# A change to a kernel

A Trainium2 kernel in raw Bass. Each change is traced through the code before it is run; then its result is given, and at the end why.

## The inputs

From the reference program:

~~~python
D_MODEL = 1024
BATCH = 1
SEQ = 1024
DEPTH = 1
D_MIX = D_MODEL
D_HGRN = D_MIX // 2
D_CONV = D_MIX - D_HGRN
HGRN_HEAD_DIM = 128
HGRN_HEADS = D_HGRN // HGRN_HEAD_DIM
CHUNK = 64
CONV_WIDTH = 31
CONV_PAD = CONV_WIDTH // 2
N_IN = 5 * D_HGRN + 2 * D_CONV
PEER_HEADS = 8
PEER_KEYS = 128
PEER_EXPERTS = PEER_KEYS * PEER_KEYS
PEER_TOPK = 16
PEER_DKEY = 256
PEER_HALF = PEER_DKEY // 2
PEER_BLOCK = 128
EPS = 1e-6
kernel_name = 'hgrn2_conformer_peer_hybrid_encoder'
_drawn_inputs = setup_inputs
def setup_inputs(seed: int = 0) -> dict:
    key = jax.random.key(seed)
    ks = jax.random.split(key, 24)
    nrm = jax.random.normal
    f32 = jnp.float32
    Dm = D_MODEL
    return {
        'x': nrm(ks[0], (BATCH, SEQ, Dm), f32),
        'c': nrm(ks[1], (BATCH, Dm), f32),
        'ada_w': nrm(ks[2], (DEPTH, Dm, 6 * Dm), f32) * (0.5 * Dm ** -0.5),
        'ada_b': nrm(ks[3], (DEPTH, 6 * Dm), f32) * 0.02,
        'norm_mix_g': 1.0 + 0.05 * nrm(ks[4], (DEPTH, Dm), f32),
        'w_in': nrm(ks[5], (DEPTH, Dm, N_IN), f32) * Dm ** -0.5,
        'lb_gamma_fwd': 0.1 * nrm(ks[6], (DEPTH + 1, D_HGRN), f32),
        'lb_gamma_bwd': 0.1 * nrm(ks[7], (DEPTH + 1, D_HGRN), f32),
        'hgrn_norm_g': 1.0 + 0.05 * nrm(ks[8], (DEPTH, D_HGRN), f32),
        'conv_w': nrm(ks[9], (DEPTH, CONV_WIDTH, D_CONV), f32) * CONV_WIDTH ** -0.5,
        'conv_b': 0.02 * nrm(ks[10], (DEPTH, D_CONV), f32),
        'conv_ln_g': 1.0 + 0.05 * nrm(ks[11], (DEPTH, D_CONV), f32),
        'conv_ln_b': 0.02 * nrm(ks[12], (DEPTH, D_CONV), f32),
        'w_out': nrm(ks[13], (DEPTH, D_MIX, Dm), f32) * D_MIX ** -0.5,
        'norm_ffn_g': 1.0 + 0.05 * nrm(ks[14], (DEPTH, Dm), f32),
        'peer_wq': nrm(ks[15], (DEPTH, Dm, PEER_HEADS * PEER_DKEY), f32) * Dm ** -0.5,
        'peer_keys1': nrm(ks[16], (DEPTH, PEER_KEYS, PEER_HALF), f32) * PEER_HALF ** -0.5,
        'peer_keys2': nrm(ks[17], (DEPTH, PEER_KEYS, PEER_HALF), f32) * PEER_HALF ** -0.5,
        'peer_u': nrm(ks[18], (DEPTH, PEER_EXPERTS, Dm), f32) * Dm ** -0.5,
        'peer_v': nrm(ks[19], (DEPTH, PEER_EXPERTS, Dm), f32),
        'final_ada_w': nrm(ks[20], (Dm, 2 * Dm), f32) * (0.5 * Dm ** -0.5),
        'final_ada_b': 0.02 * nrm(ks[21], (2 * Dm,), f32),
        'final_norm_g': 1.0 + 0.05 * nrm(ks[22], (Dm,), f32),
    }
def setup_inputs(seed=0):
    import zlib
    import numpy as np
    out = dict(_drawn_inputs(seed))
    spreads = {}
    factors = {'norm_mix_g': 2.798,
     'lb_gamma_fwd': 8.0,
     'lb_gamma_bwd': 8.0,
     'hgrn_norm_g': 3.813,
     'conv_b': 16.163,
     'conv_ln_g': 11.946,
     'conv_ln_b': 29.683,
     'norm_ffn_g': 3.073}
    for name, (base, spread) in spreads.items():
        noise = np.random.default_rng([zlib.crc32(name.encode()), seed]).standard_normal(out[name].shape)
        drawn = base * np.exp(spread * noise) if base else spread * noise
        out[name] = __import__('jax').numpy.asarray(drawn.astype(out[name].dtype))
    for name, factor in factors.items():
        out[name] = (out[name] * factor).astype(out[name].dtype)
    return out
~~~

## The kernel

This version passes the check below. Parts that the changes do not touch are left out, as marked.

~~~python
from contextlib import ExitStack
import numpy as np
import concourse.bass as bass
from concourse import mybir
F32 = mybir.dt.float32
BF16 = mybir.dt.bfloat16
F32R = mybir.dt.float32r
U32 = mybir.dt.uint32
I32 = mybir.dt.int32
ALU = mybir.AluOpType
ACT = mybir.ActivationFunctionType
AX = mybir.AxisListType
P = 128
T = 1024
D = 1024
DC = D // P
HALF = 512
# ... lines 18 to 45 left out
KB = 1024
BASE = 16512
R0 = BASE
F0 = BASE + 128 * KB
C0 = F0 + 72 * KB
# ... lines 51 to 86 left out
def step1(nc, m, io, sem):
    at = m.at
    x = at("s1_x", [P, DC, T], F32, F0)
    ada = at("s1_ada", [P, 2, DC, D], F32, R0 + 64 * KB)
    rows = at("s1_rows", [P, 2, D], F32, F0 + 62 * KB)
    sq = at("s1_sq", [P, 2, T], F32, F0 + 32 * KB)
    r = at("s1_r", [P, T], F32, F0 + 48 * KB)
    raw = at("s1_raw", [P, 2, T], F32, F0 + 40 * KB)
    lbt = at("s1_lbt", [P, 8, HEADS], F32, F0 + 61 * KB)
    col = m.col
    ctx = ExitStack()
    with ctx:
# ... lines 99 to 110 left out
        def _(sp):
            for k in range(DC):
                sp.dma_start(x[:, k, :], io["xT"][k]).then_inc(x_in[k], 16)
            for n in range(4):
                v, ks = n // 2, slice(n % 2 * 4, n % 2 * 4 + 4)
                sp.dma_start(ada[:, v, ks, :], io["ada"][v][:, ks, :]).then_inc(ada_in[n], 16)
# ... lines 117 to 120 left out
        def _(act):
# ... lines 122 to 138 left out
            for k in range(DC):
                act.wait_ge(y_ready, k + 1)
                act.activation(m.hn_hi[:, :, k, :], two(x[:, k, :]), ACT.Copy).then_inc(hi_ready, 1)
# ... lines 142 to 148 left out
        def _(pe):
# ... lines 150 to 158 left out
            for v in range(2):
                pe.wait_ge(ada_in[2 * v], 16)
                pe.wait_ge(ada_in[2 * v + 1], 16)
                for k in range(DC):
                    for h in range(2):
                        c = slice(h * HALF, (h + 1) * HALF)
# ... lines 165 to 174 left out
        def _(dve):
# ... lines 176 to 184 left out
            dve.tensor_scalar(r[:, :], ps_ss[:, :], 1.0 / D, EPS, ALU.mult, ALU.add)
# ... lines 186 to 188 left out
            for d in range(2):
                dve.tensor_tensor(lbt[:, d, :], lbt[:, 4 + 2 * d, :], lbt[:, 5 + 2 * d, :], ALU.add)
# ... lines 191 to 196 left out
            dve.tensor_scalar(m.omlb[:, :, :], m.lb[:, :, :], -1.0, 1.0, ALU.mult, ALU.add)
# ... lines 198 to 201 left out
            dve.tensor_tensor(m.mods[:, 0:2, :], ps_mod[:, :].rearrange("p (v k) -> p v k", v=2),
                              col("mod_b")[:, 0:2 * DC].rearrange("p (v k) -> p v k", v=2), ALU.add)
            dve.drain()
            dve.scalar_tensor_tensor(m.mods[:, 1, :], m.mods[:, 1, :], 1.0, col("g_mix"), ALU.add, ALU.mult)
            dve.drain()
            def remainder(k):
                dve.wait_ge(hi_ready, k + 1)
                dve.tensor_tensor(m.hn_lo[:, :, k, :], two(x[:, k, :]), m.hn_hi[:, :, k, :].bitcast(F32), ALU.subtract)
            for k in range(DC):
                dve.tensor_scalar(x[:, k, :], x[:, k, :], m.mods[:, 1, k:k + 1],
                                  m.mods[:, 0, k:k + 1], ALU.mult, ALU.add).then_inc(y_ready, 1)
# ... lines 213 to 242 left out
def project(pe, out, w_hi, w_lo, x_hi, x_lo, ks=range(DC), halves=range(2), first=0, last=DC - 1):
    for k in ks:
        for h in halves:
            c = slice(h * HALF, (h + 1) * HALF)
            pe.matmul(out[:, c], w_hi[:, k, :], x_hi[:, h, k, :], start=(k == first), stop=False)
            pe.matmul(out[:, c], w_hi[:, k, :], x_lo[:, h, k, :], start=False, stop=False)
        for h in halves:
            c = slice(h * HALF, (h + 1) * HALF)
            mm = pe.matmul(out[:, c], w_lo[:, k, :], x_hi[:, h, k, :], start=False, stop=(k == last))
    return mm
def head_inputs(m):
    h, W = Mem(), 4 * KB
    h.low = [m.at(f"head_low{d}", [P, T], F32, F0 + W * d) for d in range(2)]
    h.kk = [m.at(f"head_k{d}", [P, T], F32, F0 + W * (2 + d)) for d in range(2)]
    h.q, h.vT = (m.at(f"head_{n}", [P, T], F32, F0 + W * k) for n, k in (("q", 4), ("vT", 5)))
    return h
def step2(nc, m, io, sem):
    at, col = m.at, m.col
    A_SLOTS, A_PER = 5, 12
    head0 = m.head
    f = F0 + 28 * KB
# ... lines 264 to 268 left out
    e = R0 + 80 * KB
# ... lines 270 to 273 left out
    with ctx:
# ... lines 275 to 359 left out
        def _(pe):
            def ada_rows(items):
                for n in items:
# ... lines 363 to 366 left out
                    for h in range(2):
                        c = slice(h * HALF, (h + 1) * HALF)
# ... lines 369 to 374 left out
            for c in range(CONV_C):
                w.ready(pe, c, 0)
                pe.wait_ge(sig_ready, c + 1)
                project(pe, ps[0], w.hi[0], w.lo[0], m.hn_hi, m.hn_lo).then_inc(w.used, 1)
                w.ready(pe, c, 1)
                pe.wait_ge(glu_done, c + 1)
                project(pe, ps[1], w.hi[1], w.lo[1], m.hn_hi, m.hn_lo).then_inc(w.used, 1)
                ada_rows(range(c * A_PER, (c + 1) * A_PER))
            for n in range(4):
# ... lines 384 to 390 left out
                project(pe, ps[n % 2], w.hi[n % 2], w.lo[n % 2], m.hn_hi, m.hn_lo).then_inc(w.used, 1)
# ... lines 392 to 411 left out
        def _(dve):
# ... lines 413 to 417 left out
            for c in range(CONV_C):
# ... lines 419 to 422 left out
                dve.tensor_scalar(work[:, :], hp[:, 0:T], cw[:, c, 0:1], bias[:, c:c + 1], ALU.mult, ALU.add)
                for k in range(1, CONV_W):
                    dve.drain()
                    dst = work[:, :] if k < CONV_W - 1 else acc[:, c, :]
                    dve.scalar_tensor_tensor(dst, hp[:, k:k + T], cw[:, c, k:k + 1], work[:, :], ALU.mult, ALU.add)
                dve.drain().then_inc(conv_done, 1)
            dve.wait_ge(mod_ready, 1)
            dve.tensor_tensor(m.mods[:, 2:8, :], ps_var[:, 0:6 * DC].rearrange("p (v k) -> p v k", v=6),
                              col("mod_b")[:, 2 * DC:].rearrange("p (v k) -> p v k", v=6), ALU.add)
            dve.drain()
            for v, g in ((4, "g_ffn"), (7, "g_fin")):
                dve.scalar_tensor_tensor(m.mods[:, v, :], m.mods[:, v, :], 1.0, col(g), ALU.add, ALU.mult)
            dve.drain()
            dve.wait_ge(mu_ready, 1)
            for c in range(CONV_C):
                dve.scalar_tensor_tensor(acc[:, c, :], ps_mu[:, :], -1.0 / DCONV, acc[:, c, :], ALU.mult, ALU.add)
                dve.drain().then_inc(d_ready, 1)
            dve.wait_ge(var_ready, 1)
            dve.tensor_scalar(r[:, :], ps_var[:, :], 1.0 / DCONV, EPS, ALU.mult, ALU.add)
# ... lines 442 to 446 left out
def step3(nc, m, io, sem):
    at = m.at
    W = 4 * KB
    f = [F0 + n * W for n in range(18)]
# ... lines 451 to 457 left out
    e = R0 + 80 * KB
# ... lines 459 to 466 left out
    with ctx:
# ... lines 468 to 491 left out
        def allowed(quad, d):
            t0 = quad // 2 * CHUNK + (quad % 2 * 32 if d == 0 else 0)
            t1 = quad // 2 * CHUNK + (CHUNK if d == 0 else quad % 2 * 32 + 32)
            return slice(32 * quad, 32 * quad + 32), t0, t1
        def place(part, d, odd, i):
            first = odd if d == 0 else 1 - odd
            n = 4 * part + 2 * i + first
# ... lines 499 to 524 left out
        def _(pool):
# ... lines 526 to 535 left out
            for i, k in enumerate(FROM_DRAM):
                if i % 2 == 0:
                    pool.wait_ge(mix_hi, i + 1)
                    pool.tensor_tensor(m.hn_lo[:, :, k, :], two(raw[i][:, :]), m.hn_hi[:, :, k, :].bitcast(F32),
                                       ALU.subtract).then_inc(lo_pool, 1)
        @block.tensor
        def _(pe):
            def project_part(kind, h, ks):
                n = tile_of(kind, h)
                if 0 in ks:
# ... lines 546 to 548 left out
                mm = project(pe, ps[n % 2], w.hi[n % 2], w.lo[n % 2], m.hn_hi, m.hn_lo, ks)
                if DC - 1 in ks:
# ... lines 551 to 554 left out
            def recurrence(h):
# ... lines 556 to 590 left out
                for part in range(4):
                    for odd in range(2):
                        def products(out, j):
                            d = j // 2
                            n, c = place(part, d, odd, j % 2)
                            rows = slice(odd * CHUNK, (odd + 1) * CHUNK)
                            return pe.matmul(out, kt[d][rows, c // 2, :], vtok[rows, c // 2, :], start=True, stop=True)
                        batch(odd, products)
                    project_part("g", h, range(2 * part, 2 * part + 2))
                for b in range(2):
                    pe.wait_ge(pm_used[b], 9 * h + 8)
                for b in range(NB):
                    c = slice(b * P, (b + 1) * P)
                    pe.matmul(po[:, c], vtok[:, b, :], st[0][:, b, :], start=True, stop=False)
                    pe.matmul(po[:, c], vtok[:, b, :], st[1][:, b, :], start=False, stop=False)
                    for n in (2 * b, 2 * b + 1):
                        t = slice(n * CHUNK, (n + 1) * CHUNK)
# ... lines 608 to 627 left out
            def mix_part(k):
                for n in range(2):
                    mm = project(pe, ps[n], w.hi[n], w.lo[n], m.hn_hi, m.hn_lo, (k,), first=FROM_DRAM[0], last=HEADS - 1)
# ... lines 631 to 647 left out
        def _(act):
# ... lines 649 to 722 left out
            for h in range(HEADS):
# ... lines 724 to 747 left out
                if not nxt:
                    act.wait_ge(w.used, NT + 2)
                    for i, k in enumerate(FROM_DRAM):
                        act.wait_ge(mix_in[i], 16)
                        act.activation(m.hn_hi[:, :, k, :], two(raw[i][:, :]), ACT.Copy).then_inc(mix_hi, 1)
# ... lines 753 to 761 left out
            act.activation(m.hn_hi[:, :, HEADS - 1, :], two(o[:, :]), ACT.Copy).then_inc(mix_hi, 1)
            act.wait_ge(stored, 16 * (HEADS - 1))
        @block.vector
        def _(dve):
            chunks = lambda ap: ap.rearrange("p (n c) -> p n c", c=CHUNK)
            def prepare(h):
                for d in range(2):
# ... lines 769 to 776 left out
                    dve.tensor_tensor_scan(rev(qe[d][:, :], d), reset[:, :], rev(low[d][:, :], d), 0.0,
                                           ALU.mult, ALU.add)
# ... lines 779 to 800 left out
            for h in range(HEADS):
# ... lines 802 to 821 left out
                for part in range(4):
                    for odd in range(2):
                        dve.wait_ge(pm_ready[odd], 9 * h + 5 + part)
                    for j in range(4):
                        for d in range(2):
                            n = 4 * part + j
                            c = NCH - 1 - n if d else n
                            if n < NCH - 1:
                                slot = 2 * d + j // 2
                                dve.scalar_tensor_tensor(state[d][:, n + 1, :], state[d][:, n, :], dec[:, d, c:c + 1],
                                                         pm[c % 2][:, slot * P:(slot + 1) * P], ALU.mult, ALU.add)
# ... lines 833 to 835 left out
                if h + 1 == HEADS:
                    for i, k in enumerate(FROM_DRAM):
                        if i % 2:
                            dve.wait_ge(mix_hi, i + 1)
                            dve.tensor_tensor(m.hn_lo[:, :, k, :], two(raw[i][:, :]), m.hn_hi[:, :, k, :].bitcast(F32),
# ... lines 841 to 846 left out
                if h + 1 < HEADS:
                    prepare(h + 1)
                    for b in range(2):
                        dve.wait_ge(pm_ready[b], 9 * h + 9)
                        dve.tensor_scalar(r[:, b * HALF:(b + 1) * HALF], pm[b][:, :], 1.0 / P, EPS, ALU.mult, ALU.add)
# ... lines 852 to 854 left out
            dve.tensor_tensor(m.hn_lo[:, :, HEADS - 1, :], two(o[:, :]), m.hn_hi[:, :, HEADS - 1, :].bitcast(F32),
                              ALU.subtract).then_inc(lo_dve, 1)
def step4(nc, m, io, sem):
    at = m.at
    h1 = at("s4_h1", [P, DC, T], F32, F0)
    x = m.next_x
    sq = at("s4_sq", [P, 2, T], F32, F0 + 56 * KB)
    y = at("s4_y", [P, DC, T], F32, R0 + 80 * KB)
    r = at("s4_r", [P, T], F32, F0 + 64 * KB)
    ctx = ExitStack()
    with ctx:
# ... lines 866 to 886 left out
        def _(act):
# ... lines 888 to 898 left out
            for k in range(DC):
                act.wait_ge(xn_ready, k + 1)
                act.activation(m.hn_hi[:, :, k, :], two(y[:, k, :]), ACT.Identity, bias=m.mods[:, 3, k:k + 1])\
# ... lines 902 to 907 left out
        def _(pe):
# ... lines 909 to 919 left out
            for k in range(2, DC):
                w.ready(pe, k // 2, k % 2)
                pe.wait_ge(h1_ready, k - 1)
                project(pe, ps[k % 2], w.hi[k % 2], w.lo[k % 2], m.hn_hi, m.hn_lo).then_inc(w.used, 1)
# ... lines 924 to 929 left out
        def _(dve):
            for k in range(DC):
                dve.wait_ge(w.used, k + 3)
                dve.wait_ge(x_in[k % 2], 16 * (k // 2 + 1))
                dve.scalar_tensor_tensor(h1[:, k, :], ps[k % 2][:, :], m.mods[:, 2, k:k + 1], x[:, k % 2, :],
                                         ALU.mult, ALU.add).then_inc(h1_ready, 1)
# ... lines 936 to 938 left out
            def remainder(k):
                dve.wait_ge(y_hi, k + 1)
                dve.scalar_tensor_tensor(m.hn_lo[:, :, k, :], two(y[:, k, :]), m.mods[:, 3, k:k + 1],
                                         m.hn_hi[:, :, k, :].bitcast(F32), ALU.add, ALU.subtract)
# ... lines 943 to 950 left out
def step5(nc, m, io, sem):
    at = m.at
    q = [at(f"s5_q{s}", [P, HALF], F32, F0 + s * 4 * KB) for s in range(2)]
    sc = at("s5_sc", [P, 2, SPARSE, KEYS], F32, F0 + 8 * KB)
    ctx = ExitStack()
    with ctx:
        w = Weights(m, sem, "s5w", raw_weights(m, "s5w", F0 + 16 * KB))
# ... lines 958 to 980 left out
        def _(pe):
            w.begin(pe)
            pe.sem_inc(q_ready, 2)
            with pe.Fori(0, PH) as h:
                for s in range(2):
                    w.ready(pe, h, s)
                    pe.wait_ge(q_ready, h * 2 + s + 1)
                    project(pe, ps[s], w.hi[s], w.lo[s], m.hn_hi, m.hn_lo, halves=(0,)).then_inc(w.used, 1)
# ... lines 989 to 1022 left out
        def _(dve):
            dve.sem_inc(sc_taken, 2)
            for h in range(PH):
# ... lines 1026 to 1032 left out
                for step in range(PICK_STEPS):
                    pick_step(dve, [(m.picks[i], h, 0, sc[:, :, RANKED[i], :]) for i in range(MADE_PICKS)], step)
# ... lines 1035 to 1044 left out
        self.key = buffer("key", [P, 2 * PH, TOPK], U32)
        self.rep = [[buffer(f"rep{v}{s}", [P, KEYS]) for s in range(2)] for v in range(2)]
        self.cand = [buffer(f"cand{v}", [P, CANDS]) for v in range(2)]
        self.cand2 = [buffer(f"cand2{v}", [P, CANDS]) for v in range(2)]
        self.best = buffer("best", [P, PH, TOPK])
        self.place = buffer("place", [P, PH, TOPK], U32)
PICK_STEPS = 6
def pick_step(dve, lanes, step):
    if step == 0:
        for pk, h, v, sc in lanes:
            for n in range(2):
                dve.max(out=pk.val[:, 2 * h + n, 0:8], in_=sc[:, n, :])
    elif step == 1:
        for pk, h, v, sc in lanes:
            for n in range(2):
                best = pk.val[:, 2 * h + n, 0:8]
                dve.max_index(pk.key[:, 2 * h + n, 0:8], best, sc[:, n, :])
                dve.match_replace(out=pk.rep[v][n][:, :], in_to_replace=best, in_values=sc[:, n, :], imm_value=LOWEST)
    elif step == 2:
        for pk, h, v, sc in lanes:
            for n in range(2):
                dve.max(out=pk.val[:, 2 * h + n, 8:16], in_=pk.rep[v][n][:, :])
    elif step == 3:
        for pk, h, v, sc in lanes:
            for n in range(2):
                dve.max_index(pk.key[:, 2 * h + n, 8:16], pk.val[:, 2 * h + n, 8:16], pk.rep[v][n][:, :])
            at = 0
            for a0, a1, nb in CAND_RANGES:
                na = a1 - a0
                dve.tensor_tensor(pk.cand[v][:, at:at + na * nb].rearrange("p (a b) -> p a b", a=na),
                                  pk.val[:, 2 * h, a0:a1].unsqueeze(2).broadcast_to([P, na, nb]),
                                  pk.val[:, 2 * h + 1, 0:nb].unsqueeze(1).broadcast_to([P, na, nb]), ALU.add)
                at += na * nb
    elif step == 4:
        for pk, h, v, sc in lanes:
            dve.max(out=pk.best[:, h, 0:8], in_=pk.cand[v][:, :])
        dve.drain()
        for pk, h, v, sc in lanes:
            dve.max_index(pk.place[:, h, 0:8], pk.best[:, h, 0:8], pk.cand[v][:, :])
            dve.match_replace(out=pk.cand2[v][:, :], in_to_replace=pk.best[:, h, 0:8], in_values=pk.cand[v][:, :],
                              imm_value=LOWEST)
    else:
        for pk, h, v, sc in lanes:
            dve.max(out=pk.best[:, h, 8:16], in_=pk.cand2[v][:, :])
        dve.drain()
        for pk, h, v, sc in lanes:
# ... lines 1091 to 1097 stand in the diff
RING = 8
SIDE = 2
SIDE_ROWS = 40
def wanted(m):
    if m < SPARSE * P:
        return "u", m // P, m % P
    m -= SPARSE * P
    first = (SIDE_ROWS, 0, 0, 0)
    for rounds, blocks, skip in ((V_LEAD, 3, (0, 0, 0)), (P - SIDE_ROWS - V_LEAD, 4, (V_LEAD, V_LEAD, V_LEAD, 0))):
        if m < rounds * blocks:
            i, b = divmod(m, blocks)
            return "v", b, first[b] + skip[b] + i
        m -= rounds * blocks
    if m < 3 * SIDE_ROWS:
        i, b = divmod(m, 3)
        return "v", 1 + b, P - SIDE_ROWS + i - (V_LEAD if b == 2 else 0)
# ... lines 1114 to 1121 stand in the diff
def hot_batches(n):
    return [(a, r) for a in range(len(DENSE)) for r in range(16) if hot_tile(a, r) == n]
def rank_tile(i, x):
    if i < MADE_PICKS:
        return 4 - QT + x - 24
    return RANK_AT + (i - MADE_PICKS) * RANK_TILES + x * RANK_TILES // 32
def rank_steps(n):
    return [(i, x) for i in range(1, len(RANKED)) for x in range(24 if i < MADE_PICKS else 0, 32) if rank_tile(i, x) == n]
# ... lines 1130 to 1136 stand in the diff
def step6(nc, m, io, sem):
    at = m.at
    UR = 4
    VG, VR = 4, 2
    CR = 8
    GR = 6
    WG = 8
    slot = [at(f"s6_slot{s}", [P, D], F32, (R0, R0 + 32 * KB, F0 + 64 * KB)[s // 4] + 4 * KB * (s % 4)) for s in range(RING + SIDE)]
    hB = at("s6_hB", [P, SPARSE, D], F32, R0 + 80 * KB)
    sc = [at(f"s6_sc{s}", [P, 2 * PH, KEYS], F32, R0 + (96, 54)[s] * KB) for s in range(2)]
    eq = at("s6_eq", [P, TOPK, P], BF16, R0 + 48 * KB)
    diag = [at(f"s6_diag{s}", [P, P], F32, R0 + 52 * KB + 512 * s) for s in range(4)]
    wb = [at(f"s6_wb{s}", [P, KEYS, WT], F32, F0 + 16 * KB * s) for s in range(2)]
    hot2 = [at(f"s6_hot2{s}", [P, 4, KEYS, 2], BF16, F0 + 32 * KB + 8 * KB * s) for s in range(2)]
    hotw = [[at(f"s6_hotw{s}{x}", [P, 4, KEYS, 2], BF16, F0 + (34 + 8 * s + 2 * x) * KB) for x in range(3)] for s in range(2)]
    hot1 = [at(f"s6_hot1{s}", [P, 4, KEYS, 2], BF16, F0 + (48, 60)[s] * KB) for s in range(2)]
    gst = [at(f"s6_gst{s}", [P, HALF], F32, F0 + 50 * KB + 2 * KB * s) for s in range(2)]
    sd = [at(f"s6_sd{s}", [P, NB - SPARSE, KEYS], F32, F0 + 32 * KB + 2 * KB * s) for s in range(2)]
    ut = [at(f"s6_ut{s}", [P, DC, P], F32, R0 + 64 * KB + 4 * KB * s) for s in range(UR)]
    hn = at("s6_hn", [P, DC, HALF], F32, R0 + 16 * KB)
    ct = at("s6_ct", [P, CR, HALF], F32, R0 + 48 * KB)
    vt = [at(f"s6_vt{s}", [P, VG, D], F32, F0 + 4 * VG * KB * s) for s in range(VR)]
    gr = [at(f"s6_gr{s}", [P, 2, HALF], F32, (R0 + 96 * KB if s < 2 else R0 + 8 * KB) + 4 * KB * s) for s in range(GR)]
    wr = [at(f"s6_wr{s}", [P, HALF // WT, WG, WT], F32, (R0 + 104 * KB, F0 + 32 * KB)[s]) for s in range(2)]
    end = 0
    def small(name, shape, dt=F32):
        nonlocal end
        t = at(f"s6_{name}", shape, dt, end)
        end += -(-int(np.prod(shape[1:])) * (2 if dt == BF16 else 4) // 32) * 32
        return t
    end = R0 + 117 * KB + 512
    half = [small(f"half{s}", [P, P], U32) for s in range(2)]
    halff = [small(f"halff{s}", [P, P], BF16) for s in range(2)]
    pair = small("pair", [P, 2, P])
    assert end <= R0 + 120 * KB
    part = [at(f"s6_part{s}", [P, P], F32, R0 + 62 * KB + 512 * s) for s in range(4)]
    end = R0 + 120 * KB
    count = small("count", [P, TOPK, 2], BF16)
    pick = [small(f"pick{s}", [P, 3, P]) for s in range(2)]
    norm = small("norm", [P, 2, PH])
    share = [small(f"share{b}", [P, P]) for b in range(SPARSE)]
    row = [small(f"row{b}", [P, P], U32) for b in range(SPARSE)]
    assert end <= R0 + 128 * KB
    end = F0 + 54 * KB
    dot = [small(f"dot{b}", [P, P]) for b in range(SPARSE)]
    iota2 = small("iota2", [P, KEYS, 2], BF16)
    keyT = [small(f"keyT{s}", [P, P], BF16) for s in range(2)]
    wT = [small(f"wT{x}", [P, P], BF16) for x in range(2)]
    rest = small("rest", [P, 2, P])
    keyf = small("keyf", [P, 2, TOPK * PH, 2], BF16)
    assert end <= F0 + 59 * KB + 512
    ctx = ExitStack()
    with ctx:
        pu = ctx.enter_context(nc.psum_tensor("s6_pu", [P, 2, HALF], F32))
        pw = ctx.enter_context(nc.psum_tensor("s6_pw", [P, 2, HALF], F32))
        ph = ctx.enter_context(nc.psum_tensor("s6_ph", [P, D], F32))
        py = ctx.enter_context(nc.psum_tensor("s6_py", [P, D], F32))
        landed = [sem(f"s6_landed{s}") for s in range(RING + SIDE)]
        taken, side_done = sem("s6_taken"), sem("s6_side_done")
        row_ready, ranked = sem("s6_row_ready"), sem("s6_ranked")
        sc_in, sc_used = [sem(f"s6_sc_in{s}") for s in range(2)], sem("s6_sc_used")
        ex_in, ex_out = sem("s6_ex_in"), sem("s6_ex_out")
        h_turned, h_kept = sem("s6_h_turned"), sem("s6_h_kept")
        gelu_dot, coef_ready, diag_ready = sem("s6_gelu_dot"), sem("s6_coef_ready"), sem("s6_diag_ready")
        y_taken, y_turned, y_out = sem("s6_y_taken"), sem("s6_y_turned"), sem("s6_y_out")
        u_in = [sem(f"s6_u_in{s}") for s in range(UR)]
        hn_ready, u_done, gelu_done = sem("s6_hn_ready"), sem("s6_u_done"), sem("s6_gelu_done")
        g_stored = [sem(f"s6_g_stored{s}") for s in range(2)]
        w_stored = [sem(f"s6_w_stored{s}") for s in range(2)]
        sd_made, sd_taken, sd_stored = sem("s6_sd_made"), sem("s6_sd_taken"), [sem(f"s6_sd_stored{s}") for s in range(2)]
        hot_ready, hot1_ready, later_ready = sem("s6_hot_ready"), sem("s6_hot1_ready"), sem("s6_later_ready")
        pw_full = [sem(f"s6_pw_full{s}") for s in range(2)]
        pw_free = [sem(f"s6_pw_free{s}") for s in range(2)]
        v_in = [sem(f"s6_v_in{s}") for s in range(VR)]
        g_in = [sem(f"s6_g_in{s}") for s in range(GR)]
        w_in = [sem(f"s6_w_in{s}") for s in range(2)]
        product = sem("s6_product")
        v_done, made, kept = sem("s6_v_done"), sem("s6_made"), sem("s6_kept")
        h1_in = sem("s6_h1_in")
        block = ctx.enter_context(nc.Block())
        w4 = m.w.rearrange("c p (k t) -> p c k t", t=WT)
        UNITS = 33
        number = {wanted(i): i for i in range(SPARSE_OPS)}
        UNTIL_V = sparse_by(KEYS - 1)
        def sparse_by_v(n):
            return min(SPARSE_OPS, UNTIL_V + -(-(n + 1) * (SPARSE_OPS - UNTIL_V) // (KEYS - 2)))
        @block.sync
        def _(sp):
            for n in range(-QT, KEYS):
                i = n + QT
                if i >= UR:
# ... lines 1228 to 1235 stand in the diff
                        elif i >= MADE_PICKS + 2:
                            sp.wait_ge(sc_used, i - MADE_PICKS - 1)
                        sp.dma_start(sc[i % 2][:, :, :], m.scores[RANKED[i]]).then_inc(sc_in[i % 2], 16)
            def load_w(g):
                if g == 0:
                    for s in range(2):
                        sp.wait_ge(w_stored[s], 16 * (HALF // WT) // 2)
                    sp.wait_ge(ranked, len(DENSE))
                    sp.wait_ge(row_ready, SPARSE)
                elif g >= 2:
                    sp.wait_ge(product, WG * (g - 1))
                sp.dma_start(wr[g % 2][:, :, :, :], w4[:, :, WG * g:WG * g + WG, :]).then_inc(w_in[g % 2], 16)
            def load_g(p):
                for s in range(2):
                    sp.wait_ge(g_stored[s], 16 * (p + 1))
                if p == 0:
                    sp.wait_ge(sc_used, len(RANKED) - MADE_PICKS)
                elif p == 2:
                    sp.wait_ge(u_done, QT + KEYS)
                elif p >= GR:
                    sp.wait_ge(product, 2 * (p - GR + 1))
                sp.dma_start(gr[p % GR][:, :, :], m.g[2 * p:2 * p + 2].rearrange("a p t -> p a t")).then_inc(g_in[p % GR], 16)
            def load_v(n):
                if n >= VR:
                    sp.wait_ge(v_done, VG * (n - VR + 1))
                sp.dma_start(vt[n % VR][:, :, :], io["v_tiles"][n]).then_inc(v_in[n % VR], 16)
            load_g(0)
            load_g(1)
            load_w(0)
            for n in range(VR):
                load_v(n)
            for p in range(2, GR):
                load_g(p)
            load_w(1)
            for n in range(KEYS - VG * VR):
                if n % VG == VG - 1:
                    load_v(n // VG + VR)
                if n % 2 == 0 and n // 2 + GR < KEYS // 2:
                    load_g(n // 2 + GR)
                if n % WG == 3 and n // WG + 2 < KEYS // WG:
                    load_w(n // WG + 2)
            sp.wait_ge(v_done, KEYS)
            sp.dma_start(m.h1_back[:, :, :], m.h1.rearrange("k p t -> p k t")).then_inc(h1_in, 16)
            sp.wait_ge(h1_in, 16)
        @block.gpsimd
        def _(pool):
            def gather(s, kind, b, j):
                pool.indirect_dma_start(out=slot[s][:, :], out_offset=None, in_=io[kind],
                                        in_offset=bass.IndirectOffsetOnAxis(ap=row[b][:, j:j + 1], axis=0))\
                    .then_inc(landed[s], 16)
            def fetch(i):
                kind, b, j = wanted(i)
                if j == 0:
                    pool.wait_ge(row_ready, b + 1)
                if i >= RING:
                    pool.wait_ge(taken, i - RING + 1)
                gather(i % RING, kind, b, j)
            def fetch_side(j):
# ... lines 1294 to 1299 stand in the diff
                for i in range(asked, sparse_by(n + 1)):
                    fetch(i)
                    asked = i + 1
                for j in range(SIDE_ROWS):
                    if side_tile(j) == n + 1:
                        fetch_side(j)
            for i in range(asked, SPARSE_OPS):
                fetch(i)
        @block.tensor
        def _(pe):
            def turn_h(b, out):
                t = slice(b * P, (b + 1) * P)
                for k in range(DC):
                    d = slice(k * P, (k + 1) * P)
                    pe.matmul(out[:, d], m.hn_hi[:, 0, k, t], m.turn[:, :], start=True, stop=False)
                    mm = pe.matmul(out[:, d], m.hn_lo[:, 0, k, t], m.turn[:, :], start=False, stop=True)
                mm.then_inc(h_turned, 1)
            def u_tile(n):
                i = n + QT
                pe.wait_ge(u_in[n % UR], 16 * (i // UR + 1))
                if i >= 2:
                    pe.wait_ge(gelu_done, i - 1)
                for k in range(DC):
                    mm = pe.matmul(pu[:, n % 2, :], ut[n % UR][:, k, :], hn[:, k, :],
                                   start=(k == 0), stop=(k == DC - 1))
                mm.then_inc(u_done, 1)
            def dense_scores(i):
                pe.wait_ge(gelu_done, i + 1)
                if i >= 2:
                    pe.wait_ge(sd_taken, i - 1)
                for b in range(NB - SPARSE):
                    c = slice(b * P, (b + 1) * P)
                    mm = pe.matmul(pw[:, i % 2, c], gst[i % 2][:, c], m.keysT[:, i % 2, :], start=True, stop=True)
                mm.then_inc(sd_made, 1)
            def open_unit(unit):
                if unit < 2:
                    pe.wait_ge(sd_taken, QT - 1 + unit)
                else:
                    pe.wait_ge(pw_free[unit % 2], unit // 2)
            def turn_picks(a):
                unit = UNITS * a
                open_unit(unit)
                pe.wait_ge(ranked, a + 1)
                for v in range(3):
                    mm = pe.transpose(pw[:, unit % 2, v * P:(v + 1) * P], pick[a % 2][:, v, :], m.ident[:, :])
                mm.then_inc(pw_full[unit % 2], 1)
            def place_batch(a, r):
                n = 16 * a + r
                pe.wait_ge(hot_ready, n + 1)
                pe.wait_ge(later_ready, n + 1)
                for h in range(2):
                    unit = UNITS * a + 1 + 2 * r + h
                    open_unit(unit)
                    for j in range(4):
                        q, t = 2 * h + j // 2, j % 2
                        for x in range(3):
                            mm = pe.matmul(pw[:, unit % 2, j * P:(j + 1) * P], hot2[n % 2][:, q, :, t],
                                           hotw[n % 2][x][:, q, :, t], start=(x == 0), stop=(x == 2))
                    mm.then_inc(pw_full[unit % 2], 1)
            def add_side(j):
                s = RING + j % SIDE
                pe.wait_ge(landed[s], 16 * (j // SIDE + 1))
                pe.wait_ge(diag_ready, j + 1)
                for h in range(2):
                    c = slice(h * HALF, (h + 1) * HALF)
                    mm = pe.matmul(py[:, c], diag[j % 4][:, :], slot[s][:, c], start=(j == 0), stop=(j == SIDE_ROWS - 1))
                mm.then_inc(side_done, 1)
            turn_h(3, pu[:, :, :].rearrange("p a t -> p (a t)"))
            turn_h(2, pw[:, :, :].rearrange("p a t -> p (a t)"))
            turn_h(1, py)
            turn_h(0, ph)
            pe.wait_ge(h_kept, 3)
            pe.wait_ge(hn_ready, 1)
            for n in range(-QT, KEYS):
                u_tile(n)
                if -QT < n <= 0:
                    dense_scores(n + QT - 1)
                for a in range(len(DENSE)):
                    if n == HOT_AT[a] - 2:
                        turn_picks(a)
                for a, r in hot_batches(n - 2):
                    place_batch(a, r)
                for j in range(SIDE_ROWS):
                    if side_tile(j) == n:
                        add_side(j)
            def bank(c):
                return (pw[:, 0, :], pw[:, 1, :], pu[:, 0, :], pu[:, 1, :], py[:, 0:HALF], py[:, HALF:D],
                        ph[:, 0:HALF], ph[:, HALF:D])[c]
            for s in range(2):
                pe.wait_ge(pw_free[s], UNITS * len(DENSE) // 2)
            for n in range(KEYS):
                pe.wait_ge(v_in[n // VG % VR], 16 * (n // (VG * VR) + 1))
                pe.wait_ge(product, n + 1)
                for c in range(DC):
                    if n == 0:
                        if c == 2:
                            pe.wait_ge(gelu_done, QT + KEYS)
                        elif c == 4:
                            pe.wait_ge(y_taken, 1)
                        elif c == 6:
                            pe.wait_ge(taken, number["u", SPARSE - 1, P - 1] + 1)
                    mm = pe.matmul(bank(c), vt[n // VG % VR][:, n % VG, c * P:(c + 1) * P], ct[:, n % CR, :],
                                   start=(n == 0), stop=(n == KEYS - 1))
                    if n == KEYS - 1:
                        mm.then_inc(made, 1)
                if n < KEYS - 1:
                    mm.then_inc(v_done, 1)
            pe.drain().then_inc(v_done, 1)
            pe.wait_ge(kept, DC)
            for b in range(SPARSE):
                if b == 0:
                    pe.wait_ge(taken, SPARSE_OPS)
                if b >= 2:
                    pe.wait_ge(y_out, b - 1)
                for k in range(DC):
                    out = (pu if k < 4 else pw)[:, b % 2, k % 4 * P:(k % 4 + 1) * P]
                    mm = pe.transpose(out, hB[:, b, k * P:(k + 1) * P], m.ident[:, :])
                mm.then_inc(y_turned, 1)
        @block.scalar
        def _(act):
            def gelu_tile(n):
                act.wait_ge(u_done, QT + n + 1)
                if n >= 2:
                    act.wait_ge(g_stored[n % 2], 16 * (n // 2))
                else:
                    act.wait_ge(sd_made, QT + n - 1)
                act.activation(gst[n % 2][:, :], pu[:, n % 2, :], ACT.Gelu).then_inc(gelu_done, 1)
                act.wait_ge(gelu_done, QT + n + 1)
# ... lines 1428 to 1442 left out
            def softmax(i):
                b = RANKED[i]
# ... lines 1445 to 1494 left out
            for n in range(-QT, KEYS):
                if n < 0:
                    dense_query(n + QT)
                else:
                    gelu_tile(n)
                if -QT < n <= 0:
                    take_scores(n + QT - 1)
                for i in range(1, len(RANKED)):
                    if n == rank_tile(i, 24) + 1:
# ... lines 1504 to 1535 left out
        def _(dve):
            def weights(i):
                b = RANKED[i]
                w = share[b][:, :] if b < SPARSE else pick[DENSE.index(b) % 2][:, 2, :]
                return w.rearrange("p (h j) -> p h j", h=PH)
            def pair_of(i):
                b = RANKED[i]
                return pair if b < SPARSE else pick[DENSE.index(b) % 2]
            def places(i):
                pk = m.picks[i % MADE_PICKS]
# ... lines 1546 to 1552 left out
                dve.tensor_copy(part[2][:, :], flat)
                dve.drain().then_inc(ex_in, 1)
                for s in range(2):
                    dve.tensor_copy(part[s][:, :], half[s][:, :])
                dve.drain()
                a, x, p, y = (t[:, :] for t in part)
                dve.tensor_scalar(a, a, -1.0, 0.0, ALU.add, ALU.max)
                dve.drain()
                dve.scalar_tensor_tensor(a, x, -6.0, a, ALU.add, ALU.max)
                dve.drain()
                dve.scalar_tensor_tensor(a, p, -48.0, a, ALU.add, ALU.max)
                dve.drain()
                dve.tensor_scalar(x, a, 8.0, 8.0, ALU.mult, ALU.add)
                dve.tensor_scalar(y, a, 4.0, 24.0, ALU.mult, ALU.add)
# ... lines 1567 to 1569 left out
                dve.scalar_tensor_tensor(y, a, 48.0, y, ALU.add, ALU.min)
# ... lines 1571 to 1575 left out
            def ranked_key(i, s, step):
# ... lines 1577 to 1585 left out
                else:
                    for n in (8, 4, 2):
                        dve.tensor_tensor(eq[:, 0:n, :], eq[:, 0:n, :], eq[:, n:2 * n, :], ALU.add)
                        dve.drain()
                    dve.tensor_tensor(pair_of(i)[:, s, :], eq[:, 0, :], eq[:, 1, :], ALU.add)
                dve.drain()
            def normalise(i):
                dve.wait_ge(ex_out, i + 1)
                dve.tensor_reduce(norm[:, 0, :], weights(i), AX.X, ALU.add)
# ... lines 1595 to 1598 left out
                if RANKED[i] in DENSE:
# ... lines 1600 to 1602 left out
            def rows(i):
                dve.scalar_tensor_tensor(row[RANKED[i]][:, :], pair[:, 0, :], float(KEYS), pair[:, 1, :],
                                         ALU.mult, ALU.add).then_inc(row_ready, 1)
            def ranking(i, x):
                if x < 3 * PH:
                    if x == 0:
                        dve.wait_ge(sc_in[i % 2], 16 * ((i - MADE_PICKS) // 2 + 1))
                    pair, step = divmod(x, PICK_STEPS)
                    pick_step(dve, [(m.picks[i % MADE_PICKS], h, h % 2, sc[i % 2][:, 2 * h:2 * h + 2, :])
                                    for h in (2 * pair, 2 * pair + 1)], step)
                elif x == 24:
                    if i >= MADE_PICKS:
# ... lines 1615 to 1618 left out
                else:
                    if RANKED[i] not in DENSE:
# ... lines 1621 to 1645 left out
                    dve.wait_ge(pw_full[unit % 2], unit // 2 + 1)
                dve.tensor_tensor(hot1[n % 2][:, :, :, :], keys, spread(keyT[0]), ALU.is_equal).then_inc(hot1_ready, 1)
                dve.tensor_tensor(hot2[n % 2][:, :, :, :], keys, spread(keyT[1]), ALU.is_equal)
                dve.drain()
                dve.tensor_tensor(hotw[n % 2][0][:, :, :, :], hot1[n % 2][:, :, :, :], spread(wT[0]), ALU.mult)
                dve.drain().then_inc(hot_ready, 1)
            def coefficients(b):
                dve.wait_ge(gelu_dot, b + 1)
                dve.tensor_tensor(dot[b][:, :], dot[b][:, :], share[b][:, :], ALU.mult)
                if b == 0:
                    dve.drain().then_inc(coef_ready, 1)
                else:
                    dve.drain()
            def sparse(i):
                kind, b, j = wanted(i)
                s = slot[i % RING][:, :]
                if kind == "u":
                    if j == 0:
                        if b == 0:
                            dve.wait_ge(h_turned, SPARSE)
                        else:
                            dve.wait_ge(h_kept, 3)
                            dve.wait_ge(taken, number["u", b - 1, P - 1] + 1)
                            dve.tensor_copy(ph[:, :], hB[:, b, :])
                            dve.drain()
                    dve.wait_ge(landed[i % RING], 16 * (i // RING + 1))
                    dve.scalar_tensor_tensor(s, s, 1.0, ph[:, :], ALU.mult, ALU.mult,
                                             accum_out=dot[b][:, j:j + 1]).then_inc(taken, 1)
                    return
                y = hB[:, b, :]
                if j == 0:
                    coefficients(b)
                if b == 0 and j == SIDE_ROWS:
                    dve.wait_ge(y_taken, 1)
                dve.wait_ge(landed[i % RING], 16 * (i // RING + 1))
                if j == 0:
                    dve.tensor_scalar(y, s, dot[b][:, j:j + 1], None, ALU.mult).then_inc(taken, 1)
                else:
                    if j > (0 if b else SIDE_ROWS):
                        dve.wait_ge(taken, number["v", b, j - 1] + 1)
                    dve.scalar_tensor_tensor(y, s, dot[b][:, j:j + 1], y, ALU.mult, ALU.add).then_inc(taken, 1)
            def product_of(i):
                dve.wait_ge(g_in[i // 2 % GR], 16 * (i // (2 * GR) + 1))
                dve.wait_ge(w_in[i // WG % 2], 16 * (i // (2 * WG) + 1))
                if i >= CR:
                    dve.wait_ge(v_done, i - CR + 1)
# ... lines 1692 to 1704 stand in the diff
                steps = rank_steps(n)
                todo = sparse_by(n) - done
                for k in range(8):
                    for i, x in steps[k:k + 1]:
                        ranking(i, x)
                    if k < todo:
                        sparse(done)
                        done += 1
                        if done == P + 8:
                            coefficients(0)
                for a in range(len(DENSE)):
                    if n == HOT_AT[a] - 1:
                        take_picks(a)
                for a, r in hot_batches(n):
                    one_hots(a, r)
            LEAD = 6
            dve.wait_ge(side_done, SIDE_ROWS)
            for i in range(LEAD):
                product_of(i)
            for n in range(KEYS):
                if n + LEAD < KEYS:
                    product_of(n + LEAD)
                while done < sparse_by_v(n):
                    sparse(done)
                    done += 1
def step8(nc, m, io, sem):
    at, y = m.at, m.y
    h1 = m.h1_back
    sq = at("s8_sq", [P, 2, T], F32, R0)
    r = at("s8_r", [P, T], F32, R0 + 8 * KB)
    ctx = ExitStack()
    with ctx:
        ps_ss = ctx.enter_context(nc.psum_tensor("s8_ss", [P, T], F32))
        h2_ready, sq_ready, sq_used, ss_ready, inv, root, xn_ready, done, stored = (
            sem(f"s8_{n}") for n in ("h2", "sqr", "squ", "ss", "inv", "root", "xn", "done", "st"))
        block = ctx.enter_context(nc.Block())
        @block.sync
        def _(sp):
            for k in range(DC):
                sp.wait_ge(done, k + 1)
                sp.dma_start(two(io["out"][k]), y[:, :, k, :]).then_inc(stored, 16)
            sp.wait_ge(stored, 16 * DC)
        @block.scalar
        def _(act):
            for k in range(DC):
# ... lines 1750 to 1769 left out
        def _(dve):
            for k in range(DC):
                dve.scalar_tensor_tensor(y[:, :, k, :], y[:, :, k, :], m.mods[:, 5, k:k + 1], two(h1[:, k, :]), ALU.mult,
                                         ALU.add).then_inc(h2_ready, 1)
            dve.wait_ge(ss_ready, 1)
            dve.tensor_scalar(r[:, :], ps_ss[:, :], 1.0 / D, EPS, ALU.mult, ALU.add)
# ... lines 1776 to 1781 left out
def encoder_layer(nc, io, out, steps=7, scratch="Internal"):
    m = Mem()
    m.at = lambda name, shape, dt, off: nc.alloc_sbuf_tensor_at(name, shape, dt, offset=off)
# ... lines 1785 to 1804 left out
    m.hn_hi = m.at("hn_hi", [P, 2, DC, HALF], F32R, R0)
    m.hn_lo = m.at("hn_lo", [P, 2, DC, HALF], F32R, R0 + 32 * KB)
    m.w_hi = [m.at(f"w_hi{s}", [P, DC, P], F32R, R0 + 64 * KB + s * 8 * KB) for s in range(2)]
    m.w_lo = [m.at(f"w_lo{s}", [P, DC, P], F32R, R0 + 68 * KB + s * 8 * KB) for s in range(2)]
    m.head = head_inputs(m)
    m.picks = [Picks(m, R0 + 104 * KB + 6144 * s, s) for s in range(MADE_PICKS)]
    m.h1_back = m.at("h1_back", [P, DC, T], F32, F0)
    m.y = m.at("y", [P, 2, DC, HALF], F32, R0 + 48 * KB)
# ... lines 1813 to 1870 left out
~~~

## The check

Each version is built for the chip and then run in the instruction-level simulator with its race detector on. The run must end, and the outputs must be finite and agree with the reference within bounds. A version can fail by a data race, a semaphore race, a deadlock, NaN or inf, wrong values, a read of memory that it has not written, or a refusal by the build. The simulator fills memory that was never written with NaN and refuses most reads of bytes that still belong to an earlier tile. The race detector takes semaphore waits and drains, with what follows from them, as order. Queue order serves between TensorE's matmuls and transposes, except in the row-tile case below; on another engine it does not order a compute instruction's write after an earlier compute instruction's read, whatever the distance. It also counts as data races, when nothing orders them, two engines on one PSUM bank and 32-partition quadrant, reads included; two matmuls from different row tiles of one tiling mode into one bank and quadrant; and two Pool instructions in which different Q7 cores both read or both write the same 16 partitions, the cores being counted from each operand's start partition. A wait on an engine's compute instruction covers its earlier compute instructions. Most reads of SBUF or PSUM bytes last written under another tensor's name are refused, padding included.

## Change 1, to the kernel above

~~~diff
--- before.py
+++ after.py
@@ -1091,7 +1091,7 @@
             dve.max_index(pk.place[:, h, 8:16], pk.best[:, h, 8:16], pk.cand2[v][:, :])
     dve.drain()
 SPARSE = 4
-RANKED = (0, 1, 4, 2, 5, 6, 3, 7)
+RANKED = (0, 1, 2, 4, 5, 6, 3, 7)
 MADE_PICKS = 2
 QT = 2 * PH
 DENSE = (4, 5, 6, 7)
@@ -1114,8 +1114,8 @@
     return "v", 3, P - V_LEAD + m - 3 * SIDE_ROWS
 V_LEAD = 6
 SPARSE_OPS = 2 * SPARSE * P - SIDE_ROWS
-RANK_AT, RANK_TILES = 2, 17
-HOT_AT, HOT_TILES = (24, 55, 80, 106), (26, 22, 22, 16)
+RANK_AT, RANK_TILES = -9, 17
+HOT_AT, HOT_TILES = (30, 54, 78, 100), (22, 22, 20, 18)
 SIDE_AT, SIDE_TILES = 26, 74
 def hot_tile(a, r):
     return HOT_AT[a] + r * HOT_TILES[a] // 16
@@ -1130,7 +1130,7 @@
 def sparse_by(n):
     tenths = 0
     for t in range(-QT, n + 1):
-        tenths += 45 if t < RANK_AT else 42 if t < 22 else 32 if t < 104 else 43 if t < 123 else 50
+        tenths += 42 if t < 2 else 33 if t < 30 else 35 if t < 93 else 43 if t < 118 else 39
     return tenths // 10
 def side_tile(j):
     return SIDE_AT + j * SIDE_TILES // SIDE_ROWS
@@ -1228,8 +1228,8 @@
                     sp.wait_ge(u_done, i - UR + 1)
                 sp.dma_start(ut[n % UR][:, :, :], io["wq"][i] if n < 0 else io["u_tiles"][n]).then_inc(u_in[n % UR], 16)
                 for i in range(MADE_PICKS, len(RANKED)):
-                    if n == (UR if i < MADE_PICKS + 2 else rank_tile(i - 2, 24) + UR):
-                        if i == MADE_PICKS:
+                    if n == (UR - QT if i == MADE_PICKS else UR if i == MADE_PICKS + 1 else rank_tile(i - 2, 24) + UR):
+                        if i == MADE_PICKS + 1:
                             sp.wait_ge(hn_ready, 1)
                             for s in range(2):
                                 sp.wait_ge(sd_stored[s], 16 * QT // 2)
@@ -1294,6 +1294,8 @@
                 if j >= SIDE:
                     pool.wait_ge(side_done, j - SIDE + 1)
                 gather(RING + j % SIDE, "v", 0, j)
+            pool.tensor_tensor(hn[:, :, :], m.hn_hi[:, 1, :, :].bitcast(F32), m.hn_lo[:, 1, :, :].bitcast(F32), ALU.add)\
+                .then_inc(hn_ready, 1)
             pool.wait_ge(h_turned, SPARSE)
             asked = 0
             for n in range(-QT, KEYS):
@@ -1692,13 +1694,13 @@
                 parts = lambda ap: ap.rearrange("p (c t) -> p c t", t=WT)
                 dve.tensor_tensor(parts(ct[:, i % CR, :]), parts(gr[i // 2 % GR][:, i % 2, :]),
                                   wr[i // WG % 2][:, :, i % WG, :], ALU.mult).then_inc(product, 1)
-            dve.tensor_tensor(hn[:, :, :], m.hn_hi[:, 1, :, :].bitcast(F32), m.hn_lo[:, 1, :, :].bitcast(F32), ALU.add)\
-               .then_inc(hn_ready, 1)
             for t in range(2):
                 dve.tensor_copy(count[:, :, t], m.iota[:, 0:TOPK])
                 dve.tensor_copy(iota2[:, :, t], m.iota[:, :])
             dve.drain()
             for x in range(24, 32):
+                if x == 25:
+                    dve.wait_ge(hn_ready, 1)
                 ranking(0, x)
             done = 0
             for n in range(-QT, KEYS):
~~~

### Trace

1. Hunks in order, without judgement.
- `RANKED` becomes (0, 1, 2, 4, 5, 6, 3, 7). It indexes `m.scores`, `m.picks`, `sc`, `row`, `share` and `pick`.
- `RANK_AT` goes from 2 to -9, and `HOT_AT`/`HOT_TILES` change. These move ranking and one-hot tiles.
- `sparse_by` gets new rates, which set the pace of `fetch` and `sparse`.
- The sync queue loads `sc[0]` for i = 2 at n = `UR - QT` with no wait. The waits on `hn_ready` and `sd_stored` move to i = 3.
- Pool gains the `hn` add with `then_inc(hn_ready, 1)`.
- DVE loses that add and waits `hn_ready` inside `for x in range(24, 32)` at x == 25.

2. `RANKED`, by hand. The sparse blocks are 0, 1, 2, 3 at i = 0, 1, 2, 6, and the dense ones 4, 5, 6, 7 at i = 3, 4, 5, 7. Do `row_ready` counts still match blocks? `fetch` waits `row_ready` ≥ b + 1, and rows come in the order 0, 1, 2, 3, so each count names the right block. `turn_picks(a)` waits `ranked` ≥ a + 1, and the dense order is 4, 5, 6, 7. Both hold.

3. Rank tiles. `RANK_AT + (i - 2) * 17 + x * 17 // 32` gives i = 2: -9 to 7; i = 3: 8 to 24; i = 4: 25 to 41; i = 5: 42 to 58; i = 6: 59 to 75; i = 7: 76 to 92. `turn_picks` stands at `HOT_AT` - 2 = 28, 52, 76, 98, each after its block's last tile (24, 41, 58, 92). The last batch of a = 0 is 30 + 15 * 22 // 16 = 50, before 52; for a = 3 it is 100 + 15 * 18 // 16 = 116, before 128. No hole here.

4. Two rankings now interleave: i = 1 (x 24 to 31) runs at tiles -12 to -5, and i = 2 starts at -9. Do they share buffers? For x < 24, i = 2 uses `m.picks[0]` and `sc[0]`; i = 1 uses `m.picks[1]`, `part`, `eq` and `pair`. i = 2 reaches x = 24 at tile -9 + 12 = 3. They are disjoint, and two or three steps a tile fit the eight of `for k in range(8)`.

5. The early load of `sc[0]`. It writes R0+96 KB to R0+104 KB (16 * 128 * 4 = 8 KB). `hB` ends at 96 KB, picks start at 104 KB and `ut` covers 64 to 80 KB, so it has no neighbour there. `gr[0]` and `gr[1]` use those bytes only after `sc_used`. The source is `m.scores[2]`, a sparse block, while the dense scores behind `sd_stored` are 4 to 7. Block 4 (i = 3, n = 4) still waits both `sd_stored`. DVE waits `sc_in[0]` ≥ 16 for i = 2. For i = 4 the load comes at `rank_tile(2, 24) + UR` = 7 and waits `sc_used` ≥ 1, due at tile 3. `sc[1]` at 54 to 62 KB overlaps `hn_lo` half 1, and its load keeps the wait on `hn_ready`. The load is sound.

6. `sparse_by`. Tiles -16 to 1: 18 * 42 = 756. Tiles 2 to 29: 28 * 33 = 924, making 1680. Tiles 30 to 92: 63 * 35 = 2205, making 3885. Tiles 93 to 117: 1075, making 4960. Tiles 118 to 127: 390, making 5350. So 535 operations are done at n = 127. `SPARSE_OPS` is 984, and PE's `number["u", 3, 127] + 1` = 512 is met. Operation 384 (block 3) falls in about tile 92, after its row at tile 75. `done == P + 8` comes near tile 20, before the first side tile at 26; the scalar queue's placing of `diag` is in lines left out. No circular wait shows.

7. The Pool add. All three operands are SBUF, so Pool may touch them, and each core works on the same partitions for reads and write. `hn` (R0+16 to 32 KB) lies exactly over `hn_hi[:, 1]`, element on element, and `turn_h` reads only half 0. PE waits `hn_ready` before `u_tile`. Is there a deadlock? The add stands before `pool.wait_ge(h_turned, SPARSE)` and shows no wait of its own. It is free to run.

8. What did the DVE position of the add protect? It reads `hn_lo[:, 1]`. `hn_lo` starts at R0+32 KB and each half is 8 * 512 * 4 = 16 KB, so half 1 is R0+48 to R0+64 KB, with k = 7 at 62 to 64 KB. Buffers on top of it include `eq` (48 to 52), `diag` (52 to 54), `sc[1]` (54 to 62) and `part` at `R0 + 62 * KB + 512 * s`, four of 512 bytes, 62 to 64 KB. Earlier the add was followed by `dve.drain()` before any ranking. Now only `hn_ready` can order them.

9. Which step first writes `part`? `places` has `dve.tensor_copy(part[2][:, :], flat)` and then copies into `part[s]`. The call site is in lines left out. The printed branches give x == 24 its own arm and x > 24 the other. `ranked_key(i, s, step)` ends in an `else`, consistent with three steps for two s, six steps, plus the `normalise`/`rows` step: seven, exactly x = 25 to 31. `places` feeds them (`ex_in`), and the scalar queue tests `rank_tile(i, 24) + 1`. So `places` belongs to x = 24.

10. Run the loop. x = 24: no wait, `ranking(0, 24)` calls `places(0)`, writing `part[2]` at R0+63 KB, then `part[0]`, `part[1]` and `part[3]`. x = 25: `dve.wait_ge(hn_ready, 1)`. The wait comes one step too late for `part`, though in time for `eq`. Could something else order Pool's read before it? DVE's preceding lines are the copies into `count` and `iota2` and a drain of DVE alone; none waits on Pool. The Trainium skill's overview says engines run in parallel and synchronise only through semaphores. DVE writes and Pool reads of `hn_lo[:, 1, 7, :]` are unordered.

11. Effect on values: were `part` written first, `hn` for k = 7 would be wrong. The missing order is itself what the detector counts, on every schedule. A wait inside the unseen lines 1546 to 1552 or 1615 to 1618 is the one thing that could save it, and nothing printed suggests one.

12. Weighing: ranking, loads and pacing hold. The fault met first is the write of `part` in the x = 24 step against Pool's read of `hn_lo` half 1, with the wait at x == 25. The forecast is a data race.

Verdict before the run: it fails with a data race (chance of passing: 13 in 100).

### Result

The version failed with a data race.

~~~text
RaceCondition: Single-core race (core 0)
WRITE(s6_part2_5839) without proper synchronization with prior op READ(hn_lo_62) which is Pool instruction #79, but this WRITE is only synchronized with Pool instructions through #78.
Prior Instruction I-6517 :  PL TensorTensor out=[dt.float32@s6_hn_5820_set:[[4096, 128], [1, 4096]]] in=[dt.float32@hn_hi_61_set+4096:[[8192, 128], [1, 4096]], dt.float32@hn_lo_62_set+4096:[[8192, 128], [1, 4096]]] op=AluOpType.add  update:S[s6_hn_ready]++1
Current Instruction I-17894 : DVE TensorCopy out=[dt.float32@s6_part2_5839_set:[[128, 128], [1, 128]]] in=[dt.uint32@pk0_place_84_set:[[128, 128], [1, 128]]] 
~~~

## Trying a fix

Steps 8 to 10 found this fault: the write is `s6_part2`, made by `ranking(0, 24)`, and the prior read is Pool's `tensor_tensor` of `hn_lo` half 1, instruction #79, whose increment of `s6_hn_ready` DVE awaits only at x == 25. The repair puts that wait before x == 24.

~~~diff
--- before.py
+++ after.py
@@ -1700,5 +1700,5 @@
             dve.drain()
             for x in range(24, 32):
-                if x == 25:
+                if x == 24:
                     dve.wait_ge(hn_ready, 1)
                 ranking(0, x)
~~~

With the wait ahead of x == 24, every DVE write to `part` and `eq` follows Pool's read, and Pool's add waits for nothing that DVE makes, so no circle arises. The scalar queue likely places `diag` and its own writes after DVE steps, and `sc[1]` keeps its wait. The remaining risk is a second fault hidden by the first: the new pacing of `sparse_by` and the interleaved rankings, which the trace checked only in printed lines. Chance of passing: 82 in 100.

The patched version deadlocked.

~~~text
DeadlockException: Deadlock detected!
simulate(): machine quiescent with 10 timeline(s) still parked — deadlock:
  Core 0: ACT waits for PE, PE waits for ACT.
  The program has branches, so an instruction said to be still to come may never run.
  Core 0: ACT is stuck at I-16300 (Activation, kernel.py:1459): s6_pw_full1 (Sem146) is 15 and must be >= 16. PE I-11951 (Matmult, kernel.py:1346) would add 1, but comes 3 instructions after I-11948, where PE is stuck; 50 more instructions would add to it.
  Core 0: PE is stuck at I-11948 (EventSemaphore, just before kernel.py:1346): s6_pw_free1 (Sem148) is 15 and must be >= 16. ACT I-16300 (Activation, kernel.py:1459) would add 1, but ACT is stuck at it; 50 more instructions would add to it.
[cut]
~~~

### A second try, on top of the first

The race is gone; the deadlock was hidden behind it. PE waits for `s6_pw_free1` at 16 while `s6_pw_full1` is 15. `open_unit` asks `unit // 2`, so PE is at unit 33, `turn_picks(1)`, and unit 31 of `place_batch(0, 15)` is unissued. Change 1's `HOT_AT`/`HOT_TILES` line did it: the last batch of a = 0 has tile 30 + 15 * 22 // 16 = 50 and is placed at 52, where `turn_picks(1)` (54 - 2) comes first. The same tie stands at 76 (54 + 20 + 2) and 98 (78 + 18 + 2). Trace step 3 compared the batch's own tile, without the two of `hot_batches(n - 2)`. Each last placing has to fall before the next turn. Shorter spans supply that without moving turns or the order shared with ACT and DVE.

~~~diff
--- before.py
+++ after.py
@@ -1116,5 +1116,5 @@
 SPARSE_OPS = 2 * SPARSE * P - SIDE_ROWS
 RANK_AT, RANK_TILES = -9, 17
-HOT_AT, HOT_TILES = (30, 54, 78, 100), (22, 22, 20, 18)
+HOT_AT, HOT_TILES = (30, 54, 78, 100), (21, 21, 19, 18)
 SIDE_AT, SIDE_TILES = 26, 74
 def hot_tile(a, r):
~~~

The last batches now fall at tiles 49, 73 and 95, are placed at 51, 75 and 97, and the turns follow at 52, 76 and 98; the last block ends at 118. The gap of five tiles from last batch to next `HOT_AT` equals the kernel's old smallest one, 75 to 80. Each span stays above 16, so no tile holds two batches. Left-out ACT lines likely follow the same tiles; a later fault could still hide behind the deadlock. Chance of passing: 88 in 100.

The patched version passed the check.

The pass confirms both causes: the race went with the first patch and the deadlock with the second, and the patched version was not run on a chip. Both are cures. DVE's `places(0)` no longer overlaps Pool's add, and the one-hot spans are 21, 21 and 19 tiles, not 22, 22 and 20. Calling `place_batch` before `turn_picks` in PE's trip is another place, not proven, since ACT's order is left out.

## Why change 1 failed

What decides the race is a rule of the check: between two engines only semaphore waits and drains give order. The Trainium skill's overview agrees that engines synchronise only through semaphores. Before the change the add stood on DVE itself, and a `dve.drain()` followed it before any ranking.

The deadlock has its own rule. A queue runs in program order, so a wait cannot be met by a release that depends on a later instruction of the same queue. Before the change the last placings stood at tiles 50, 77 and 102, and the next turns at 53, 78 and 104, so unit numbers rose in PE's queue.

A chip would be exposed to the race too: an early DVE write gives Pool false bytes for k = 7 of `hn` (not run).

The trace in hindsight. The forecast of a data race was right. Steps 8 to 10 decided it: the byte overlap, then a wait one step late. Steps 9 and 10 placed the call of `places` by inference from left-out lines; the message confirms the unprotected write.

Step 3 is false: "50, before 52; [...] No hole here." Tile 50 is when DVE makes batch 15 of a = 0; PE places it at tile 52, after `turn_picks(1)` in the same trip. The run after the first patch deadlocked there, and the patched version, with the last batches a tile earlier, passed. Step 12's "ranking, loads and pacing hold" leaves this fault out.

Two smaller slips: step 8's list of buffers over `hn_lo` half 1 omits `m.y` and `ct` (R0+48 to 64 KB), the latter harmless because DVE first writes it after its wait on `side_done`; and step 1 has `RANKED` index `m.picks`, though `m.picks[i % MADE_PICKS]` goes by i.

To carry over. When an operation moves to another engine, list every buffer laid over the bytes it reads or writes, and check that semaphore order, direct or through another engine, stands between the operation and each access on another engine that conflicts with it. When tile constants move, compare the consumer's tile and its order within the trip, not the producer's.
